# A change to a kernel

A Trainium2 kernel in raw Bass. Each change is traced through the code before it is run; then its result is given, and at the end why.

## The inputs

From the reference program:

~~~python
D_MODEL = 1024
BATCH = 1
SEQ = 512
DEPTH = 1
EXPAND = 2
D_MIX = EXPAND * D_MODEL
HEAD_DIM = 64
D_SSM = D_MIX // 2
D_ATT = D_MIX - D_SSM
H_SSM = D_SSM // HEAD_DIM
H_ATT = D_ATT // HEAD_DIM
SSM_GROUPS = 2
SSM_HPG = H_SSM // SSM_GROUPS
D_STATE = 128
CONV_K = 4
CONV_DIM = D_SSM + 2 * SSM_GROUPS * D_STATE
SSD_CHUNK = 128
DT_MIN = 0.001
DT_MAX = 0.1
ATT_BLOCK = 128
N_EXPERT_GROUPS = 4
EXPERTS_PER_GROUP = 8
N_EXPERTS = N_EXPERT_GROUPS * EXPERTS_PER_GROUP
D_EXPERT = D_MODEL // 4
TOP_K_IN_GROUP = 2
EPS = 1e-6
OFF_Z = 0
OFF_XBC = OFF_Z + D_SSM
OFF_DT = OFF_XBC + CONV_DIM
OFF_Q = OFF_DT + H_SSM
OFF_K = OFF_Q + D_ATT
OFF_V = OFF_K + D_ATT
OFF_F = OFF_V + D_ATT
IN_COLS = OFF_F + H_ATT
kernel_name = "hybrid_ssd_fox_hmoe"
_drawn_inputs = setup_inputs
def setup_inputs(seed: int = 0) -> dict:
    key = jax.random.key(seed)
    ks = jax.random.split(key, 24)
    f32 = jnp.float32
    nrm = lambda k, shp, sc: (jax.random.normal(k, shp, f32) * sc).astype(f32)
    gain = lambda k, shp: 1.0 + 0.05 * jax.random.normal(k, shp, f32)
    dt0 = jnp.exp(jax.random.uniform(ks[5], (DEPTH, H_SSM), f32, np.log(DT_MIN), np.log(DT_MAX)))
    return {
        "x": jax.random.normal(ks[0], (BATCH, SEQ, D_MODEL), f32),
        "norm_mix_w": gain(ks[1], (DEPTH, D_MODEL)),
        "w_in": nrm(ks[2], (DEPTH, D_MODEL, IN_COLS), D_MODEL ** -0.5),
        "conv_w": nrm(ks[3], (DEPTH, CONV_K, CONV_DIM), CONV_K ** -0.5),
        "conv_b": nrm(ks[4], (DEPTH, CONV_DIM), 0.01),
        "dt_bias": dt0 + jnp.log(-jnp.expm1(-dt0)),
        "a_log": jnp.log(jax.random.uniform(ks[6], (DEPTH, H_SSM), f32, 1.0, 16.0)),
        "d_skip": gain(ks[7], (DEPTH, H_SSM)),
        "ssm_norm_w": gain(ks[8], (DEPTH, D_SSM)),
        "q_norm_w": gain(ks[9], (DEPTH, HEAD_DIM)),
        "k_norm_w": gain(ks[10], (DEPTH, HEAD_DIM)),
        "fox_f_bias": 3.0 + 0.5 * jax.random.normal(ks[11], (DEPTH, H_ATT), f32),
        "att_out_norm_w": gain(ks[12], (DEPTH, D_ATT)),
        "w_out": nrm(ks[13], (DEPTH, D_MIX, D_MODEL), D_MIX ** -0.5),
        "norm_ffn_w": gain(ks[14], (DEPTH, D_MODEL)),
        "w_router_group": nrm(ks[15], (DEPTH, D_MODEL, N_EXPERT_GROUPS), D_MODEL ** -0.5),
        "b_router_group": nrm(ks[16], (DEPTH, N_EXPERT_GROUPS), 0.01),
        "w_router_expert": nrm(ks[17], (DEPTH, D_MODEL, N_EXPERTS), D_MODEL ** -0.5),
        "b_router_expert": nrm(ks[18], (DEPTH, N_EXPERTS), 0.01),
        "w_expert_gate": nrm(ks[19], (DEPTH, N_EXPERTS, D_MODEL, D_EXPERT), D_MODEL ** -0.5),
        "w_expert_up": nrm(ks[20], (DEPTH, N_EXPERTS, D_MODEL, D_EXPERT), D_MODEL ** -0.5),
        "w_expert_down": nrm(ks[21], (DEPTH, N_EXPERTS, D_EXPERT, D_MODEL), D_EXPERT ** -0.5),
    }
def setup_inputs(seed=0):
    import zlib
    import numpy as np
    out = dict(_drawn_inputs(seed))
    spreads = {}
    factors = {'conv_b': 4.764, 'b_router_group': 7.827, 'b_router_expert': 6.448}
    for name, (base, spread) in spreads.items():
        noise = np.random.default_rng([zlib.crc32(name.encode()), seed]).standard_normal(out[name].shape)
        drawn = base * np.exp(spread * noise) if base else spread * noise
        out[name] = __import__('jax').numpy.asarray(drawn.astype(out[name].dtype))
    for name, factor in factors.items():
        out[name] = (out[name] * factor).astype(out[name].dtype)
    return out
~~~

## The kernel

This version passes the check below. Parts that the changes do not touch are left out, as marked.

~~~python
from contextlib import ExitStack
import concourse.bass as bass
from concourse import mybir
ALU = mybir.AluOpType
ACT = mybir.ActivationFunctionType
AX = mybir.AxisListType.X
F32 = mybir.dt.float32
F32R = mybir.dt.float32r
BF16 = mybir.dt.bfloat16
I32 = mybir.dt.int32
P = 128
D = 1024
T = 512
TC = T // P
KC = D // P
H = 16
HD = 64
DS = 1024
CONV_K = 4
OFF_Z, OFF_XBC = 0, DS
OFF_DT = OFF_XBC + DS + 512
OFF_Q = OFF_DT + H
OFF_K = OFF_Q + DS
OFF_V = OFF_K + DS
OFF_F = OFF_V + DS
NG, NEG = 4, 8
NE = NG * NEG
DE = 256
EPS = 1e-6
MASKED = -1e30
CAP = 64
NPAIR = NE // 2
ROUNDS = T // CAP
NO_ROW = 4 * T
BLK = 512
RAW = 6
HL = 10
BLOCKS = ([("xbc", 2), ("xbc", 0), ("xbc", 1), ("z", 0), ("z", 1), ("q", 0), ("q", 1), ("k", 0), ("k", 1),
           ("v", 0), ("v", 1), ("so", 0), ("so", 1), ("ao", 0), ("ao", 1)])
NSLOT = len(BLOCKS) * KC
N_XBC, N_Z, N_QK, N_V, N_SO, N_AO, N_END = 0, 12, 20, 36, 44, 52, 60
FEAT = [8, 9, 10, 11, 0, 1, 2, 3, 4, 5, 6, 7]
TRANSPOSED = [n for n in range(12) if FEAT[n] < 10]
T_X, T_QK, T_SY, T_P, T_AY, T_XN, T_END = 8, 18, 34, 42, 106, 114, 122
NU = TC * H
CV_MIX, CV_SSM, CV_ATT, CV_TAP, CV_CB, CV_Q, CV_K, CV_N = 0, 8, 16, 24, 72, 84, 85, 86
def hybrid_layer(nc, x, norm_mix_w, w_in, conv_w, conv_b, dt_bias, a_log, d_skip, ssm_norm_w, q_norm_w, k_norm_w,
                 fox_f_bias, att_out_norm_w, w_out, norm_ffn_w, w_router_group, b_router_group, w_router_expert,
                 b_router_expert, w_expert_gate, w_expert_up, w_expert_down, out):
    x, out, w_in, w_out = x[0], out[0], w_in[0], w_out[0]
    xn_dram = nc.dram_tensor("xn_rows", [T, D], F32).ap()
    slots_dram = nc.dram_tensor("slots", [T * NE, 4], I32).ap()
    slots_by_pos = slots_dram.rearrange("(s e) w -> s (e w)", e=NE)
    with ExitStack() as ctx:
        uid = [0]
        def sb(name, shape, dt=F32, where=ctx):
            return where.enter_context(nc.sbuf_tensor("s_" + name, shape, dt))
        def overlay(name, kbytes, *groups):
            got = {}
            for group in groups:
                with ExitStack() as inner:
                    for n, shape, dt in group:
                        got[n] = sb(n, shape, dt, inner)
            sb(name, [P, kbytes * 256])
            return got
        sems = {}
        def sem(name):
            if name not in sems:
                sems[name] = ctx.enter_context(nc.semaphore(name))
            return sems[name]
        m = {}
        m.update(overlay("region_w", 52,
                         [("raw", [P, RAW, BLK], F32), ("wh", [P, HL, BLK], F32R), ("wl", [P, HL, BLK], F32R)],
                         [("dn1", [P, 2, 2, D], F32), ("gu1", [P, 2, 2, KC, DE], F32)]))
        m.update(overlay("region_qk", 48,
                         [("xin", [P, TC, D], F32), ("hTf", [P, KC, T], F32)],
                         [("qT", [P, KC, T], F32), ("kT", [P, KC, T], F32), ("X", [P, TC, D], F32)],
                         [("ayTh", [P, KC, T], F32R), ("ayTl", [P, KC, T], F32R)],
                         [("xn", [P, TC, D], F32)],
                         [("gu2", [P, 2, 2, KC, DE], F32), ("dn2", [P, 2, 2, D], F32)]))
        m.update(overlay("region_h", 16, [("hTh", [P, KC, T], F32R)], [("ya", [P, TC, D], F32)], [("xnT", [P, KC, T], F32)],
                         [("xg", [P, 2, D], F32), ("xgT", [P, 2, KC, P], F32)]))
        m.update(overlay("region_s", 51,
                         [("hTl", [P, KC, T], F32R), ("Btm", [P, TC, 256], F32), ("BC", [P, 4, T], F32),
                          ("up", [P, 2, T + 3], F32), ("acc", [P, 2, T], F32), ("xs", [P, 2, T], F32), ("dtfT", [P, T // 2], F32)],
                         [("pad_s", [P, 28 * 256], F32), ("dec", [P, 2, BLK], F32), ("M", [P, 2, BLK], F32), ("Xs", [P, DS], F32),
                          ("Hst", [P, DS], F32), ("y", [P, DS], F32), ("yo", [P, BLK], F32), ("cbs", [P, 256], F32)],
                         [("gu0", [P, 2, 2, KC, DE], F32), ("dn0", [P, 2, 2, D], F32)]))
        m.update(overlay("region_t", 14,
                         [("sq", [P, BLK], F32), ("qn", [P, 2, BLK], F32), ("slot_init", [P, 512], I32),
                          ("wdtf", [P, KC, 32], F32), ("cb3", [P, TC, 96], BF16), ("vecs", [CV_N, P], F32)]
                         + [(n, [P, TC, 32], F32) for n in ("u", "ab", "ew", "w1", "rw", "cor", "res")],
                         [("Pe", [P, 3, T], F32), ("PT", [P, 2, T], F32), ("yTf", [P, 2, T], F32)],
                         [("wffn", [P, D], F32), ("lgT", [P, T // 2], F32), ("wr", [P, KC, NG + NE], F32), ("lg", [P, TC, NG + NE], F32),
                          ("gsel", [P, TC, NG, NEG], F32), ("E12", [P, 2, TC, NE], F32), ("t12", [P, 2, TC, NE], F32)]
                         + [(n, [P, TC, NEG], F32) for n in ("sel", "sel2", "oh", "t8")]
                         + [(n, [P, TC, NE], F32) for n in ("occ",)],
# ... lines 98 to 136 left out
        ps = [ctx.enter_context(nc.psum_tensor(f"bank{i}", [P, 512], F32)) for i in range(8)]
        raw, wh, wl = m["raw"], m["wh"], m["wl"]
        xin, hTf, hTh, hTl = m["xin"], m["hTf"], m["hTh"], m["hTl"]
# ... lines 140 to 142 left out
        Pe, PT, yTf = m["Pe"], m["PT"], m["yTf"]
        V = X
# ... lines 145 to 148 left out
        def heads(ap, n=HD):
            return ap.rearrange("p (h d) -> p h d", d=n)
        def over(ap, *shape):
            return ap.unsqueeze(len(ap.shape)).broadcast_to(list(shape))
        def slot_source(i):
            kind, j = BLOCKS[i // KC]
            k = i % KC
            if kind in ("so", "ao"):
                r = (DS if kind == "ao" else 0) + k * P
                return w_out[r:r + P, j * BLK:(j + 1) * BLK]
            c = {"xbc": OFF_XBC, "z": OFF_Z, "q": OFF_Q, "k": OFF_K, "v": OFF_V}[kind] + j * BLK
            return w_in[k * P:(k + 1) * P, c:c + BLK]
        def pass_read(eng, n):
            if n < N_Z:
                eng.wait_ge(sem("up_copied"), n + 1)
            elif n < N_QK:
                eng.wait_ge(sem("z_silu"), n - N_Z + 1)
            elif n < N_V:
                eng.wait_ge(sem("qk_scaled"), n - N_QK + 1)
            elif n < N_SO:
                eng.wait_ge(sem("v_copied"), n - N_V + 1)
            else:
                eng.wait_ge(sem("residual_added"), n - N_SO + 1)
        def slot_read(eng, i):
            b, k = divmod(i, KC)
            if k < KC - 1:
                eng.wait_ge(sem("slot_used"), b * (KC - 1) + k + 1)
            else:
                eng.wait_ge(sem("pass_done"), 4 * b + 4)
        def low_made(eng, what, i):
            eng.wait_ge(sem(f"{what}_low_{'dve' if i % 2 else 'pool'}"), i // 2 + 1)
        def low_part(eng, what, i, low, full, high):
            eng.wait_ge(sem(what + "_high"), i + 1)
            eng.tensor_tensor(low, full, high.bitcast(F32), ALU.subtract)\
                .then_inc(sem(f"{what}_low_{'dve' if i % 2 else 'pool'}"), 1)
        def weight_low(eng, i):
            low_part(eng, "w", i, wl[:, i % HL, :], raw[:, i % RAW, :], wh[:, i % HL, :])
        def input_low(eng, k):
            low_part(eng, "hT", k, hTl[:, k, :], hTf[:, k, :], hTh[:, k, :])
        def output_low(eng, k, group):
            hi, lo = ((hTh, hTl), (m["ayTh"], m["ayTl"]))[group]
            low_part(eng, "yT", group * KC + k, lo[:, k, :], yTf[:, k % 2, :], hi[:, k, :])
        def slots_after(n):
            b, j = divmod(n, 4)
            first = b * KC + HL
            took = range(first, first + KC - 1) if j == 2 else range(first + KC - 1, first + KC) if j == 3 else ()
            return [i for i in took if i < NSLOT]
        def t_read(eng, i):
            if i < T_X:
                eng.wait_ge(sem("hT_scaled"), i + 1)
            elif i < T_QK:
                eng.wait_ge(sem("x_rows"), i - T_X + 1)
            elif i < T_SY:
                eng.wait_ge(sem("qkT_stored"), i - T_QK + 1)
            elif i < T_P:
                eng.wait_ge(sem("yT_scaled"), i - T_SY + 1)
            elif i < T_AY:
                pt_stored(eng, i - T_P)
            elif i < T_XN:
                eng.wait_ge(sem("yT_scaled"), KC + i - T_AY + 1)
            else:
                xnT_stored(eng, i - T_XN)
        def xnT_stored(eng, k):
            eng.wait_ge(sem("xnT_stored_act" if k % 2 == 0 else "xnT_stored_dve"), k // 2 + 1)
        def pt_stored(eng, v):
            eng.wait_ge(sem("pt_stored_act" if v % 2 == 0 else "pt_stored_dve"), v // 2 + 1)
        def tbank(i):
            return ps[2 + i % 2]
        def load_weight_slot(sp, i):
            if i >= RAW:
                low_made(sp, "w", i - RAW)
            sp.dma_start(raw[:, i % RAW, :], slot_source(i)).then_inc(sem(f"raw_in{i % RAW}"), 16)
        def gate_up_buffer(p, r4):
            if isinstance(p, int) and p < 3:
                return p, 2
            return (0, p + 1) if r4 % 2 else (1, p)
        def down_buffer(p, r4):
            if isinstance(p, int) and p < 4:
                return p, 2
            return (0, p - 1) if r4 % 2 else (1, p)
        def load_gate_up(sp, p, b, wrap=False, parts=(0, 1, 2, 3)):
            e = p % NPAIR if wrap else p
            for half in range(2):
                for which, w in ((0, w_expert_gate), (1, w_expert_up)):
                    if 2 * half + which not in parts:
                        continue
                    src = w[0][bass.ds(e + half * NPAIR, 1)].rearrange("e (k p) f -> p (e k) f", p=P)
                    sp.dma_start(m[f"gu{b}"][:, half, which, :, :], src).then_inc(sem(f"gu_in{b}"), 16)
        def load_down(sp, p, b, wrap=False):
            e = p % NPAIR if wrap else p
            for half in range(2):
                src = w_expert_down[0][bass.ds(e + half * NPAIR, 1)].rearrange("e (k p) n -> p (e k) n", p=P)
                sp.dma_start(m[f"dn{b}"][:, half, :, :], src).then_inc(sem(f"dn_in{b}"), 16)
        def load_experts(sp, p, b, free, wrap=False):
            sp.wait_ge(sem("gate_up_done"), free)
            load_gate_up(sp, p, b, wrap)
            sp.wait_ge(sem("down_done"), free)
            load_down(sp, p, b, wrap)
        def experts(eng, expert):
            for r in range(4):
                expert(r, r, first=r < 2)
            with eng.Fori(1, NPAIR // 4) as it:
                for r in range(4):
                    expert(it * 4 + r, r)
            eng.wait_ge(sem("most_known"), 1)
            over_cap = eng.value_load(most_i[0:1, 0:1])
            with eng.If(over_cap > CAP):
                with eng.Fori(NPAIR // 4, ROUNDS * NPAIR // 4) as it:
                    for r in range(4):
                        expert(it * 4 + r, r)
        block = ctx.enter_context(nc.Block())
        @block.sync
        def _(sp):
# ... lines 262 to 279 left out
            for i in range(N_AO // 4 * KC, NSLOT):
                load_weight_slot(sp, i)
            sp.wait_ge(sem("pass_done"), N_AO)
            load_gate_up(sp, 0, 0)
            load_down(sp, 0, 0)
            sp.wait_ge(sem("pv_done"), NU)
            load_down(sp, 2, 2)
            sp.wait_ge(sem("pass_done"), N_AO + 4)
            for i in range(NSLOT - RAW, NSLOT):
                low_made(sp, "w", i)
            load_down(sp, 1, 1)
            sp.wait_ge(sem("pass_done"), N_END)
            load_gate_up(sp, 1, 1)
            for c in range(TC):
# ... lines 294 to 325 left out
        def _(pool):
            count = [0]
            def step():
                count[0] += 1
                return count[0]
# ... lines 331 to 368 left out
            for field in (0, 1, 3):
                for k in range(2):
                    pool.tensor_copy(pay[:, k, :, field], tok[:]).then_inc(sem("tokens_known" if field == 3 and k else "pool_seq"), 1)
                    if field < 3 or k == 0:
                        pool.wait_ge(sem("pool_seq"), step())
# ... lines 374 to 378 left out
            pool.dma_start(slots_dram.rearrange("(p s) w -> p (s w)", p=P), init[:]).then_inc(sem("slots_cleared"), 16)
            def lows(first, end):
                for i in range(first, end, 2):
                    weight_low(pool, i)
            for k in range(0, KC, 2):
                input_low(pool, k)
            def scaled_x(c):
                if c < TC - 1:
                    if c:
                        pool.wait_ge(sem("state_done"), 2 * c)
                    pool.tensor_tensor(heads(Xs[:]), heads(X[:, c, :]), over(dte[:, c, :], P, H, HD), ALU.mult)\
                        .then_inc(sem("x_to_end"), 1)
                if c:
                    pool.wait_ge(sem("gated"), c)
                pool.tensor_tensor(heads(y[:]), heads(X[:, c, :]), over(dskip[:], P, H, HD), ALU.mult)\
                    .then_inc(sem("y_skip"), 1)
            def gate(c):
                pool.wait_ge(sem("y_whole"), 2 * c + 2)
                pool.wait_ge(sem("z_silu"), TC + c + 1)
                pool.tensor_tensor(zs[:, c, :], y[:], zs[:, c, :], ALU.mult).then_inc(sem("gated"), 1)
            lows(0, KC * 5)
            pool.wait_ge(sem("scales_known"), 1)
            pool.wait_ge(sem("x_rows"), 10)
            pool.wait_ge(sem("dskip_in"), 16)
            scaled_x(0)
            lows(KC * 5, KC * 6)
            for c in range(TC - 1):
                gate(c)
                lows(KC * (6 + c), KC * (7 + c))
                scaled_x(c + 1)
            lows(KC * 9, KC * 10)
            gate(TC - 1)
            lows(KC * 10, KC * 11 + HL)
            for k in range(0, KC, 2):
                output_low(pool, k, 0)
            lows(KC * 11 + HL, KC * 13 + HL)
            for k in range(0, KC, 2):
                output_low(pool, k, 1)
            lows(KC * 13 + HL, NSLOT)
            pool.wait_ge(sem("slots_cleared"), 16)
            pool.wait_ge(sem("payload_ready"), 1)
            for k in range(2):
                for c in range(TC):
                    pool.indirect_dma_start(
                        out=slots_dram[:, :], out_offset=bass.IndirectOffsetOnAxis(ap=dest_i[:, k, c:c + 1], axis=0),
# ... lines 424 to 426 left out
            def held(n):
                pool.wait_ge(sem("pool_seq"), n + count[0])
                pool.tensor_tensor(spare[0:1, 0:1], ones[0:1, 0:1], ones[0:1, 0:1], ALU.mult).then_inc(sem("pool_seq"), 1)
# ... lines 430 to 460 left out
            def scatter(p, r4, n):
                j = r4 % 2
                if not isinstance(p, int) or p:
                    pool.wait_ge(sem(f"rows_out{1 - j}"), (p + j) * 8)
                pool.wait_ge(sem("y_scaled_act"), p + 1)
                pool.wait_ge(sem("y_scaled_dve"), p + 1)
                held(n)
                pool.indirect_dma_start(out=out[:, :], out_offset=bass.IndirectOffsetOnAxis(ap=slot[:, r4, 1:2], axis=0),
                                        in_=m["yrow"][:, j, :], in_offset=None, bounds_check=T - 1, oob_is_err=False,
                                        compute_op=ALU.add).then_inc(sem(f"rows_out{j}"), 16)
# ... lines 471 to 499 left out
        def _(act):
            def rstd(total, ln, r, name, scale, width):
                act.activation(ln, total, ACT.Ln, bias=eps[:], scale=1.0 / width).then_inc(sem(name + "_ln"), 1)
                act.wait_ge(sem(name + "_ln"), scale)
                act.activation(r, ln, ACT.Exp, scale=-0.5).then_inc(sem(name + "_rstd"), 1)
# ... lines 505 to 520 left out
            for k in range(KC):
                act.wait_ge(sem("hT_scaled"), k + 1)
                act.activation(hTh[:, k, :], hTf[:, k, :], ACT.Copy).then_inc(sem("hT_high"), 1)
            def high(i):
                act.wait_ge(sem(f"raw_in{i % RAW}"), 16 * (i // RAW + 1))
                if i >= HL:
                    slot_read(act, i - HL)
                act.activation(wh[:, i % HL, :], raw[:, i % RAW, :], ACT.Copy).then_inc(sem("w_high"), 1)
            for i in range(HL):
                high(i)
# ... lines 531 to 536 left out
            def highs_after(n):
                for i in slots_after(n):
                    high(i)
            def silu_x(n):
                act.wait_ge(sem("conv_done"), n + 1)
                f = FEAT[n]
                if f < 8:
                    if n >= 6:
                        act.wait_ge(sem("x_transposed"), n - 2 - 1)
                    dst = xs[:, n % 2, :]
                else:
                    dst = BC[:, f - 8, :]
                act.activation(dst, acc[:, n % 2, :], ACT.Silu).then_inc(sem("x_silu"), 1)
            for n in range(N_XBC, N_Z):
                act.wait_ge(sem("pass_done"), n + 1)
                if n >= 2:
                    act.wait_ge(sem("conv_done"), n - 1)
                act.activation(up[:, n % 2, 3:], ps[n % 2][:], ACT.Copy).then_inc(sem("up_copied"), 1)
                if n:
                    silu_x(n - 1)
# ... lines 557 to 562 left out
            for n in range(N_Z, N_QK):
                i = n - N_Z
                act.wait_ge(sem("pass_done"), n + 1)
                act.activation(zs[:, n % 4, (i // 4) * BLK:(i // 4 + 1) * BLK], ps[n % 2][:], ACT.Silu)\
                    .then_inc(sem("z_silu"), 1)
                highs_after(n)
            def qk_square(i):
                act.wait_ge(sem("pass_done"), N_QK + i + 1)
                if i:
                    act.wait_ge(sem("qk_sum"), i)
                act.activation(m["sq"][:], ps[i % 2][:], ACT.Square).then_inc(sem("qk_squared"), 1)
            def qk_rstd(i):
                act.wait_ge(sem("qk_sum"), i + 1)
                rstd(qss[:, i, :], qss[:, i, :], qr[:, i, :], "qk", i + 1, HD)
            def qk_store(i):
                act.wait_ge(sem("qk_transposed"), i + 1)
                b, c = (i // 4) % 2, i % 4
                dst = (qT if i < 8 else kT)[:, 4 * b:4 * b + 4, c * P:(c + 1) * P]
                src = tbank(T_QK + i)[:].rearrange("p (r t) -> p r t", r=4)
                act.activation(dst, src, ACT.Copy, scale=qkw[:] if i < 8 else 1.0).then_inc(sem("qkT_stored"), 1)
            def decays(c, w):
                act.wait_ge(sem("seg_done"), 4 * c + w + 1)
                if 4 * c + w >= 2:
                    act.wait_ge(sem("m_done"), 4 * c + w - 1)
                for h in range(4 * w, 4 * w + 4):
                    q = (h % 4) * P
                    last = act.activation(dec[:, w % 2, q:q + P], ps[5 + w % 2][:, q:q + P], ACT.Exp, bias=ncum[:, c, h:h + 1])
                last.then_inc(sem("decay_exp"), 1)
            def cb_copy(c):
                act.wait_ge(sem("cb_done"), c + 1)
                if c:
                    act.wait_ge(sem("m_done"), 4 * c)
                act.activation(cbs[:], ps[4][:, 0:256], ACT.Copy).then_inc(sem("cb_copied"), 1)
            def y_square(c):
                act.wait_ge(sem("gated"), c + 1)
                act.activation(Xs[:], zs[:, c, :], ACT.Square, accum_out=yss[:, c:c + 1]).then_inc(sem("y_squared"), 1)
                act.wait_ge(sem("y_squared"), c + 1)
# ... lines 600 to 605 left out
                if i % 4 == 0:
                    cb_copy(i // 4)
                    decays(i // 4, 0)
                    decays(i // 4, 1)
                if i % 4 == 1:
                    decays(i // 4, 2)
                    decays(i // 4, 3)
                highs_after(n)
            qk_store(15)
            for i in range(8):
                n = N_V + i
                act.wait_ge(sem("pass_done"), n + 1)
                if i == 0:
                    act.wait_ge(sem("diag_done"), 4 * TC)
                    act.wait_ge(sem("y_skip"), TC)
                act.activation(V[:, i % 4, (i // 4) * BLK:(i // 4 + 1) * BLK], ps[n % 2][:], ACT.Copy).then_inc(sem("v_copied"), 1)
                highs_after(n)
                if i == 2:
                    for c in range(TC):
                        y_square(c)
                    rstd(yss[:], yln[:], rs_s[:], "y", 1, DS)
            def y_high(k, group):
                act.wait_ge(sem("yT_scaled"), group * KC + k + 1)
                if k == 0:
                    act.wait_ge(sem("pass_done"), N_SO - 1 if group == 0 else N_AO - 1 + 1)
                hi = (hTh, m["ayTh"])[group]
                act.activation(hi[:, k, :], yTf[:, k % 2, :], ACT.Copy).then_inc(sem("yT_high"), 1)
            for k in range(KC):
                y_high(k, 0)
            for n in range(N_SO, N_AO):
                act.wait_ge(sem("pass_done"), n + 1)
                highs_after(n)
            def p_exp(v):
                n = P * (v // H + 1)
                act.wait_ge(sem("max_known"), v + 1)
                if v >= 3:
                    act.wait_ge(sem("p_transposed"), v - 2)
                act.activation(Pe[:, v % 3, 0:n], ps[4 + v % 3][:, 0:n], ACT.Exp, bias=nmax[:, v:v + 1],
                               accum_out=rsum[:, v:v + 1]).then_inc(sem("p_exp"), 1)
            def pt_store(v):
                n = P * (v // H + 1)
                act.wait_ge(sem("p_transposed"), v + 1)
                if v >= 2:
                    act.wait_ge(sem("pv_done"), v - 1)
                act.activation(PT[:, v % 2, 0:n], tbank(T_P + v)[:, 0:n], ACT.Copy).then_inc(sem("pt_stored_act"), 1)
            act.wait_ge(sem("slots_cleared"), 16)
            for v in range(NU + 1):
                if v < NU:
                    p_exp(v)
                if v >= 1 and (v - 1) % 2 == 0:
                    pt_store(v - 1)
            act.preload_act_table_set("natural_log")
# ... lines 658 to 666 left out
            for k in range(KC):
                if k == 0:
                    act.wait_ge(sem("s_done"), NU)
                y_high(k, 1)
            for n in range(N_AO, N_AO + 4):
                act.wait_ge(sem("pass_done"), n + 1)
                highs_after(n)
            act.preload_act_table_set("natural_log")
# ... lines 675 to 687 left out
            for k in range(0, KC, 2):
                act.wait_ge(sem("xn_transposed"), k + 1)
                act.activation(m["xnT"][:, k, :], tbank(T_XN + k)[:], ACT.Copy).then_inc(sem("xnT_stored_act"), 1)
            act.wait_ge(sem("router_done"), 1)
            act.activation(lgT[HD:HD + NG + NE, :], ps[4][HD:HD + NG + NE, 0:T // 2], ACT.Copy).then_inc(sem("logits_copied"), 1)
            act.wait_ge(sem("group_shifted"), 1)
            act.activation(gex[:], gex[:], ACT.Exp).then_inc(sem("group_exp"), 1)
            act.wait_ge(sem("pair_diff"), 1)
            act.activation(e2, e2, ACT.Exp).then_inc(sem("pair_exp"), 1)
            def expert(p, r4, first=False):
                j = r4 % 2
                act.wait_ge(sem("xg_transposed"), p + 1)
                if not first:
                    act.wait_ge(sem("gate_up_done"), p - 1)
                act.activation(m["xgT"][:, j, 0:4, :].rearrange("p k t -> p (k t)"), ps[2][:], ACT.Copy).then_inc(sem("xgT_act"), 1)
                act.wait_ge(sem("gate_up_done"), p + 1)
                if not first or j:
# ... lines 705 to 707 left out
                if not first:
                    act.wait_ge(sem(f"rows_out{j}"), (p - j) * 8)
                act.activation(m["yrow"][:, j, 0:BLK], ps[6][:], ACT.Copy, scale=slot[:, r4, 2:3].bitcast(F32))\
                    .then_inc(sem("y_scaled_act"), 1)
            experts(act, expert)
        @block.tensor
        def _(pe):
# ... lines 715 to 731 left out
            def three(dst, ah, al, bh, bl, start, stop):
                pe.matmul(dst, ah, bh, start=start, stop=False)
                pe.matmul(dst, ah, bl, start=False, stop=False)
                return pe.matmul(dst, al, bh, start=False, stop=stop)
            def one_pass(n):
                b, j = divmod(n, 4)
                kind = BLOCKS[b][0]
                if n >= 2 and n not in (N_AO, N_AO + 1):
                    pass_read(pe, n - 2)
                if n in (N_AO, N_AO + 1):
                    pe.wait_ge(sem("ya_stored"), 6 + n - N_AO + 1)
                hi, lo = (m["ayTh"], m["ayTl"]) if kind == "ao" else (hTh, hTl)
                for k in range(KC):
                    i = b * KC + k
                    if j == 0:
                        low_made(pe, "w", i)
                        if kind == "so":
                            low_made(pe, "yT", k)
                        elif kind == "ao":
                            low_made(pe, "yT", KC + k)
                        elif n == 0:
                            low_made(pe, "hT", k)
                    s = i % HL
                    if kind == "xbc":
                        f = slice(j * P, (j + 1) * P)
                        last = three(ps[n % 2][:], wh[:, s, f], wl[:, s, f], hTh[:, k, :], hTl[:, k, :], k == 0, k == KC - 1)
                    else:
                        t = slice(j * P, (j + 1) * P)
                        last = three(ps[n % 2][:], hi[:, k, t], lo[:, k, t], wh[:, s, :], wl[:, s, :], k == 0, k == KC - 1)
                    if j == 3 and k < KC - 1:
                        last.then_inc(sem("slot_used"), 1)
                last.then_inc(sem("pass_done"), 1)
            def x_transpose(q):
                n = TRANSPOSED[q]
                f = FEAT[n]
                pe.wait_ge(sem("x_silu"), n + 1)
                t_read(pe, T_X + q - 2)
                src = xs[:, n % 2, :] if f < 8 else BC[:, f - 8, :]
                for c in range(TC):
                    last = pe.transpose(tbank(T_X + q)[:, c * P:(c + 1) * P], src[:, c * P:(c + 1) * P], ident[:])
                last.then_inc(sem("x_transposed"), 1)
            def small_sums():
                pe.wait_ge(sem("dtf_copied"), 2)
                for c in range(TC):
                    at = slice(c // 2 * HD, c // 2 * HD + 32)
                    last = pe.transpose(ps[6 + c // 2][:, c % 2 * 32:(c % 2 + 1) * 32], m["dtfT"][at, c % 2 * P:(c % 2 + 1) * P],
                                        ident[at, at])
                last.then_inc(sem("dtf_rows"), 1)
            def small_cums():
                pe.wait_ge(sem("logs_known"), 1)
                pe.wait_ge(sem("const_tri"), 2)
                pe.wait_ge(sem("const_ones"), 1)
                flat = lf[:].rearrange("p c h -> p (c h)")
                pe.matmul(ps[7][:, 0:P], tri[:], flat, start=True, stop=True)
                pe.matmul(ps[7][:, P:2 * P], ones[:], flat, start=True, stop=True).then_inc(sem("cums_done"), 1)
            def small_rows():
                pe.wait_ge(sem("parts_known"), 1)
                pe.wait_ge(sem("const_masks"), 1)
                for c in range(TC):
                    last = pe.transpose(ps[5][0:96, :].bitcast(BF16)[:, c * P:(c + 1) * P], cb3[:, c, :], ident_b[:])
                last.then_inc(sem("crow_done"), 1)
# ... lines 793 to 804 left out
            def seg(c, w):
                v = 4 * c + w
                if v >= 2:
                    pe.wait_ge(sem("decay_exp"), v - 1)
                for h in range(4 * w, 4 * w + 4):
                    dst = ps[5 + w % 2][:, (h % 4) * P:(h % 4 + 1) * P]
                    pe.matmul(dst, hsel[:, h:h + 1].broadcast_to([96, P]), crow[:, c * P:(c + 1) * P], start=True, stop=False)
                    last = pe.matmul(dst, ident_b[:], mask_ssd[:], start=False, stop=True)
                last.then_inc(sem("seg_done"), 1)
# ... lines 814 to 827 left out
            def cb(c):
                if c:
                    pe.wait_ge(sem("state_kept"), 2 * c - 1)
                for g in range(2):
                    last = pe.matmul(ps[4][:, g * P:(g + 1) * P], BC[:, g, c * P:(c + 1) * P], BC[:, 2 + g, c * P:(c + 1) * P],
                                     start=True, stop=True)
                last.then_inc(sem("cb_done"), 1)
            def y_off(c, g):
                if g == 0:
                    pe.wait_ge(sem("cb_copied"), c + 1)
                else:
                    pe.wait_ge(sem("y_off_scaled"), 2 * (c - 1) + 1)
                pe.wait_ge(sem("state_kept"), 2 * (c - 1) + g + 1)
                pe.matmul(ps[4][:], BC[:, 2 + g, c * P:(c + 1) * P], Hst[:, g * BLK:(g + 1) * BLK], start=True, stop=True)\
                    .then_inc(sem("y_off_done"), 1)
            def state(c, g):
                pe.wait_ge(sem("x_to_end"), c + 1)
                if g == 0:
                    if c:
                        pe.wait_ge(sem("y_off_scaled"), 2 * c)
                    else:
                        pe.wait_ge(sem("cb_copied"), 1)
                else:
                    pe.wait_ge(sem("y_diag"), 2 * c + 2)
                pe.matmul(ps[4 if g == 0 else 7][:], Btm[:, c, g * P:(g + 1) * P], Xs[:, g * BLK:(g + 1) * BLK],
                          start=True, stop=True).then_inc(sem("state_done"), 1)
            def qk_transpose(i):
                pe.wait_ge(sem("qk_scaled"), i + 1)
                t_read(pe, T_QK + i - 2)
                for r in range(4):
                    last = pe.transpose(tbank(T_QK + i)[:, r * P:(r + 1) * P], m["qn"][:, i % 2, r * P:(r + 1) * P], ident[:])
                last.then_inc(sem("qk_transposed"), 1)
            pe.wait_ge(sem("crow_copied"), 1)
            for i in range(17):
                if i < 16:
                    one_pass(N_QK + i)
                else:
                    one_pass(N_V)
                if i >= 1:
                    qk_transpose(i - 1)
# ... lines 868 to 880 left out
                if step == 1:
                    if c:
                        y_off(c, 1)
                    diag(c, 2)
                    diag(c, 3)
                if step == 2 and c < TC - 1:
                    state(c, 0)
                    state(c, 1)
                if step == 3 and c < TC - 1:
                    cb(c + 1)
                    seg(c + 1, 0)
                    seg(c + 1, 1)
            for n in range(N_V + 1, N_SO):
                one_pass(n)
            def y_transpose(k, group):
                i = (T_SY, T_AY)[group] + k
                t_read(pe, i - 2)
                src = (zs, ya)[group]
                for c in range(TC):
                    if group == 0:
                        pe.wait_ge(sem("gated"), c + 1)
                    last = pe.transpose(tbank(i)[:, c * P:(c + 1) * P], src[:, c, k * P:(k + 1) * P], ident[:])
                last.then_inc(sem("sy_transposed" if group == 0 else "ay_transposed"), 1)
            for k in range(KC):
                y_transpose(k, 0)
            for n in range(N_SO, N_AO):
                one_pass(n)
            def scores(v):
                qb, h = divmod(v, H)
                n = P * (qb + 1)
                if v >= 3:
                    pe.wait_ge(sem("p_exp"), v - 2)
                r = slice((h % 2) * HD, (h % 2 + 1) * HD)
                s = ps[4 + v % 3]
                pe.matmul(s[:, 0:n], qT[r, h // 2, qb * P:(qb + 1) * P], kT[r, h // 2, 0:n], start=True, stop=False)
                pe.matmul(s[:, 0:n], hsel[:, H + h:H + h + 1].broadcast_to([96, P]), crow[:, 0:n], start=False, stop=True)
                pe.matmul(s[:, qb * P:n], ident_b[:], mask_att[:], start=False, stop=True, skip_group_check=True)\
                    .then_inc(sem("s_done"), 1)
            def p_transpose(v):
                pe.wait_ge(sem("p_exp"), v + 1)
                t_read(pe, T_P + v - 2)
                for kb in range(v // H + 1):
                    last = pe.transpose(tbank(T_P + v)[:, kb * P:(kb + 1) * P], Pe[:, v % 3, kb * P:(kb + 1) * P], ident[:])
                last.then_inc(sem("p_transposed"), 1)
# ... lines 925 to 953 left out
            def router(k):
                xnT_stored(pe, k)
                for half in range(2):
                    last = pe.matmul(ps[4][half * HD:half * HD + NG + NE, 0:T // 2], wr[:, k, :],
                                     m["xnT"][:, k, half * T // 2:(half + 1) * T // 2], start=(k == 0), stop=(k == KC - 1))
                return last
# ... lines 960 to 1029 left out
        def _(dve):
            count = [0]
            def step():
                count[0] += 1
                return count[0]
# ... lines 1035 to 1118 left out
            dve.wait_ge(sem("parts_known"), 1)
            def lows_after(n):
                for i in slots_after(n):
                    if i % 2:
                        weight_low(dve, i)
            def crow_copy():
                dve.wait_ge(sem("crow_done"), 1)
                dve.tensor_copy(crow[:], ps[5][0:96, :].bitcast(BF16)[:, 0:T]).then_inc(sem("crow_copied"), 1)
# ... lines 1127 to 1142 left out
            def x_rows(q):
                dve.wait_ge(sem("x_transposed"), q + 1)
                f = FEAT[TRANSPOSED[q]]
                dst = X[:, :, f * P:(f + 1) * P] if f < 8 else Btm[:, :, (f - 8) * P:(f - 7) * P]
                dve.tensor_copy(dst, tbank(T_X + q)[:].rearrange("p (c t) -> p c t", c=TC)).then_inc(sem("x_rows"), 1)
# ... lines 1148 to 1161 left out
            def qk_sum(i):
                dve.wait_ge(sem("qk_squared"), i + 1)
                dve.tensor_reduce(qss[:, i, :], heads(m["sq"][:]), AX, ALU.add).then_inc(sem("qk_sum"), 1)
            def qk_scale(i):
                dve.wait_ge(sem("qk_rstd"), i + 1)
                if i >= 2:
                    dve.wait_ge(sem("qk_transposed"), i - 1)
                dve.tensor_tensor(heads(m["qn"][:, i % 2, :]), heads(ps[i % 2][:]), over(qr[:, i, :], P, 8, HD), ALU.mult)\
                    .then_inc(sem("qk_scaled"), 1)
            def m_product(c, w):
                v = 4 * c + w
                dve.wait_ge(sem("decay_exp"), v + 1)
                dve.wait_ge(sem("cb_copied"), c + 1)
                if v >= 2:
                    dve.wait_ge(sem("diag_done"), v - 1)
                g = w // 2
                for h in range(4 * w, 4 * w + 4):
                    q = slice((h % 4) * P, (h % 4 + 1) * P)
                    last = dve.scalar_tensor_tensor(out=M[:, w % 2, q], in0=dec[:, w % 2, q], scalar=sp[:, c, h:h + 1],
                                                    in1=cbs[:, g * P:(g + 1) * P], op0=ALU.mult, op1=ALU.mult)
                last.then_inc(sem("m_done"), 1)
# ... lines 1183 to 1196 left out
            def state_keep(c, g):
                cols = slice(g * BLK, (g + 1) * BLK)
                if c:
                    dve.wait_ge(sem("y_off_done"), 2 * (c - 1) + g + 1)
                    dve.tensor_tensor(heads(Hst[:, cols]), heads(Hst[:, cols]), over(etot[:, c, 8 * g:8 * g + 8], P, 8, HD), ALU.mult)\
                        .then_inc(sem("dve_seq"), 1)
                    dve.wait_ge(sem("dve_seq"), step())
                dve.wait_ge(sem("state_done"), 2 * c + g + 1)
                bank = ps[4 if g == 0 else 7][:]
                if c:
                    dve.tensor_tensor(Hst[:, cols], Hst[:, cols], bank, ALU.add).then_inc(sem("state_kept"), 1)
                else:
                    dve.tensor_copy(Hst[:, cols], bank).then_inc(sem("state_kept"), 1)
                dve.wait_ge(sem("state_kept"), 2 * c + g + 1)
            for i in range(16):
# ... lines 1212 to 1218 left out
                    m_product(c, 2)
                    m_product(c, 3)
                    y_add(c, 0)
                if i % 4 == 2:
                    y_add(c, 1)
                if i % 4 == 3 and c < TC - 1:
                    state_keep(c, 0)
                    state_keep(c, 1)
                lows_after(N_QK + i)
            for n in range(N_V, N_SO):
                lows_after(n)
            def yT_scale(k, group):
                dve.wait_ge(sem("sy_transposed" if group == 0 else "ay_transposed"), k + 1)
                if k >= 2:
                    low_made(dve, "yT", group * KC + k - 2)
                col = (CV_SSM, CV_ATT)[group] + k
                dve.tensor_scalar(yTf[:, k % 2, :], tbank((T_SY, T_AY)[group] + k)[:], cvec[:, col:col + 1], None, ALU.mult)\
                    .then_inc(sem("yT_scaled"), 1)
            def add_residual(i):
                n = N_SO + i
                dve.wait_ge(sem("pass_done"), n + 1)
                r = rs_s if i < 8 else rs_a
                dst = zs[:, i % 4, (i // 4 % 2) * BLK:(i // 4 % 2 + 1) * BLK]
                dve.scalar_tensor_tensor(out=dst, in0=ps[n % 2][:], scalar=r[:, i % 4:i % 4 + 1], in1=dst, op0=ALU.mult, op1=ALU.add)\
                    .then_inc(sem("residual_added"), 1)
                lows_after(n)
            def transposed_output(group):
                for k in range(KC + 1):
                    if k < KC:
                        yT_scale(k, group)
                    if k % 2 == 0 and k:
                        output_low(dve, k - 1, group)
            transposed_output(0)
            dve.wait_ge(sem("residual_in"), 16)
            dve.wait_ge(sem("y_rstd"), 1)
            for i in range(8):
                add_residual(i)
            def row_max(v):
                n = P * (v // H + 1)
                dve.wait_ge(sem("s_done"), v + 1)
                dve.tensor_reduce(nmax[:, v:v + 1], ps[4 + v % 3][:, 0:n], AX, ALU.max, negate=True).then_inc(sem("max_known"), 1)
            def pt_store(v):
                n = P * (v // H + 1)
                dve.wait_ge(sem("p_transposed"), v + 1)
                if v >= 2:
                    dve.wait_ge(sem("pv_done"), v - 1)
                dve.tensor_copy(PT[:, v % 2, 0:n], tbank(T_P + v)[:, 0:n]).then_inc(sem("pt_stored_dve"), 1)
            def ya_store(w):
                qb, g = divmod(w, 2)
                dve.wait_ge(sem("pv_done"), 8 * w + 8)
                dve.reciprocal(rinv[:, 8 * w:8 * w + 8], rsum[:, 8 * w:8 * w + 8]).then_inc(sem("dve_seq"), 1)
                dve.wait_ge(sem("dve_seq"), step())
                if w == 0:
                    dve.wait_ge(sem("pass_done"), N_AO)
                dve.tensor_tensor(heads(ya[:, qb, g * BLK:(g + 1) * BLK]), heads(ps[w % 2][:]), over(rinv[:, 8 * w:8 * w + 8], P, 8, HD),
                                  ALU.mult).then_inc(sem("ya_stored"), 1)
            for v in range(NU + 4):
                if v < NU:
                    row_max(v)
                if 1 <= v <= NU and (v - 1) % 2 == 1:
                    pt_store(v - 1)
                if v >= 4 and (v - 4) % 8 == 7:
                    ya_store((v - 4) // 8)
            transposed_output(1)
            dve.wait_ge(sem("ya_rstd"), 1)
            dve.wait_ge(sem("residual_added"), 8)
            for i in range(8, 16):
                add_residual(i)
            dve.wait_ge(sem("f_rstd"), 1)
            dve.wait_ge(sem("wffn_in"), 16)
            dve.wait_ge(sem("residual_added"), 16)
            for c in range(TC):
                dve.scalar_tensor_tensor(out=xn[:, c, :], in0=zs[:, c, :], scalar=rf[:, c:c + 1], in1=m["wffn"][:], op0=ALU.mult,
# ... lines 1292 to 1304 left out
            def first_max(vals, top, at, tmp, n):
                dve.tensor_reduce(top, vals, AX, ALU.max).then_inc(sem("dve_seq"), 1)
                dve.wait_ge(sem("dve_seq"), step())
                dve.tensor_tensor(tmp, vals, over(top, P, TC, n), ALU.is_lt).then_inc(sem("dve_seq"), 1)
                dve.wait_ge(sem("dve_seq"), step())
                dve.scalar_tensor_tensor(out=tmp, in0=tmp, scalar=float(NE), in1=iota[:, 0:n].unsqueeze(1).broadcast_to([P, TC, n]),
                                         op0=ALU.mult, op1=ALU.add).then_inc(sem("dve_seq"), 1)
                dve.wait_ge(sem("dve_seq"), step())
                dve.tensor_reduce(at, tmp, AX, ALU.min).then_inc(sem("dve_seq"), 1)
                dve.wait_ge(sem("dve_seq"), step())
            def one_hot(dst, at, n):
                dve.tensor_tensor(dst, iota[:, 0:n].unsqueeze(1).broadcast_to([P, TC, n]), over(at, P, TC, n), ALU.is_equal)\
                    .then_inc(sem("dve_seq"), 1)
                dve.wait_ge(sem("dve_seq"), step())
# ... lines 1319 to 1393 left out
_INS = ["x", "norm_mix_w", "w_in", "conv_w", "conv_b", "dt_bias", "a_log", "d_skip", "ssm_norm_w", "q_norm_w", "k_norm_w",
        "fox_f_bias", "att_out_norm_w", "w_out", "norm_ffn_w", "w_router_group", "b_router_group", "w_router_expert",
        "b_router_expert", "w_expert_gate", "w_expert_up", "w_expert_down"]
def kernel(**inputs):
# ... lines 1398 to 1403 left out
    for name in _INS:
        a = _np.ascontiguousarray(inputs[name])
        arrays[f"in_{name}_dram"] = a
        args.append(nc.dram_tensor(f"in_{name}_dram", a.shape, _mybir.dt.from_np(a.dtype), kind="ExternalInput").ap())
    args.append(nc.dram_tensor("out_0_dram", (1, T, D), _mybir.dt.float32, kind="ExternalOutput").ap())
# ... lines 1409 to 1412 left out
~~~

## The check

Each version is built for the chip and then run in the instruction-level simulator with its race detector on. The run must end, and the outputs must be finite and agree with the reference within bounds. A version can fail by a data race, a semaphore race, a deadlock, NaN or inf, wrong values, a read of memory that it has not written, or a refusal by the build. The simulator fills memory that was never written with NaN and refuses most reads of bytes that still belong to an earlier tile.

## Change 1, to the kernel above

~~~diff
--- before.py
+++ after.py
@@ -85,6 +85,7 @@
                           ("up", [P, 2, T + 3], F32), ("acc", [P, 2, T], F32), ("xs", [P, 2, T], F32), ("dtfT", [P, T // 2], F32)],
                          [("pad_s", [P, 28 * 256], F32), ("dec", [P, 2, BLK], F32), ("M", [P, 2, BLK], F32), ("Xs", [P, DS], F32),
                           ("Hst", [P, DS], F32), ("y", [P, DS], F32), ("yo", [P, BLK], F32), ("cbs", [P, 256], F32)],
+                         [("pad_y", [P, 16 * 256], F32), ("syTh", [P, KC, T], F32R), ("syTl", [P, KC, T], F32R)],
                          [("gu0", [P, 2, 2, KC, DE], F32), ("dn0", [P, 2, 2, D], F32)]))
         m.update(overlay("region_t", 14,
                          [("sq", [P, BLK], F32), ("qn", [P, 2, BLK], F32), ("slot_init", [P, 512], I32),
@@ -186,7 +187,7 @@
         def input_low(eng, k):
             low_part(eng, "hT", k, hTl[:, k, :], hTf[:, k, :], hTh[:, k, :])
         def output_low(eng, k, group):
-            hi, lo = ((hTh, hTl), (m["ayTh"], m["ayTl"]))[group]
+            hi, lo = ((m["syTh"], m["syTl"]), (m["ayTh"], m["ayTl"]))[group]
             low_part(eng, "yT", group * KC + k, lo[:, k, :], yTf[:, k % 2, :], hi[:, k, :])
         def slots_after(n):
             b, j = divmod(n, 4)
@@ -408,10 +409,10 @@
                 scaled_x(c + 1)
             lows(KC * 9, KC * 10)
             gate(TC - 1)
-            lows(KC * 10, KC * 11 + HL)
+            lows(KC * 10, KC * 10 + HL)
             for k in range(0, KC, 2):
                 output_low(pool, k, 0)
-            lows(KC * 11 + HL, KC * 13 + HL)
+            lows(KC * 10 + HL, KC * 13 + HL)
             for k in range(0, KC, 2):
                 output_low(pool, k, 1)
             lows(KC * 13 + HL, NSLOT)
@@ -612,6 +613,14 @@
                     decays(i // 4, 3)
                 highs_after(n)
             qk_store(15)
+            def y_high(k, group):
+                act.wait_ge(sem("yT_scaled"), group * KC + k + 1)
+                if k == 0:
+                    act.wait_ge(sem("gated"), TC)
+                    if group:
+                        act.wait_ge(sem("pass_done"), N_AO)
+                hi = (m["syTh"], m["ayTh"])[group]
+                act.activation(hi[:, k, :], yTf[:, k % 2, :], ACT.Copy).then_inc(sem("yT_high"), 1)
             for i in range(8):
                 n = N_V + i
                 act.wait_ge(sem("pass_done"), n + 1)
@@ -624,14 +633,9 @@
                     for c in range(TC):
                         y_square(c)
                     rstd(yss[:], yln[:], rs_s[:], "y", 1, DS)
-            def y_high(k, group):
-                act.wait_ge(sem("yT_scaled"), group * KC + k + 1)
-                if k == 0:
-                    act.wait_ge(sem("pass_done"), N_SO - 1 if group == 0 else N_AO - 1 + 1)
-                hi = (hTh, m["ayTh"])[group]
-                act.activation(hi[:, k, :], yTf[:, k % 2, :], ACT.Copy).then_inc(sem("yT_high"), 1)
-            for k in range(KC):
-                y_high(k, 0)
+                if 3 <= i < 7:
+                    y_high(2 * i - 6, 0)
+                    y_high(2 * i - 5, 0)
             for n in range(N_SO, N_AO):
                 act.wait_ge(sem("pass_done"), n + 1)
                 highs_after(n)
@@ -740,7 +744,7 @@
                     pass_read(pe, n - 2)
                 if n in (N_AO, N_AO + 1):
                     pe.wait_ge(sem("ya_stored"), 6 + n - N_AO + 1)
-                hi, lo = (m["ayTh"], m["ayTl"]) if kind == "ao" else (hTh, hTl)
+                hi, lo = {"ao": (m["ayTh"], m["ayTl"]), "so": (m["syTh"], m["syTl"])}.get(kind, (hTh, hTl))
                 for k in range(KC):
                     i = b * KC + k
                     if j == 0:
@@ -890,8 +894,6 @@
                     cb(c + 1)
                     seg(c + 1, 0)
                     seg(c + 1, 1)
-            for n in range(N_V + 1, N_SO):
-                one_pass(n)
             def y_transpose(k, group):
                 i = (T_SY, T_AY)[group] + k
                 t_read(pe, i - 2)
@@ -901,8 +903,12 @@
                         pe.wait_ge(sem("gated"), c + 1)
                     last = pe.transpose(tbank(i)[:, c * P:(c + 1) * P], src[:, c, k * P:(k + 1) * P], ident[:])
                 last.then_inc(sem("sy_transposed" if group == 0 else "ay_transposed"), 1)
-            for k in range(KC):
-                y_transpose(k, 0)
+            for n in range(N_V + 1, N_SO):
+                one_pass(n)
+                i = n - N_V
+                if 3 <= i < 7:
+                    y_transpose(2 * i - 6, 0)
+                    y_transpose(2 * i - 5, 0)
             for n in range(N_SO, N_AO):
                 one_pass(n)
             def scores(v):
@@ -1225,8 +1231,6 @@
                     state_keep(c, 0)
                     state_keep(c, 1)
                 lows_after(N_QK + i)
-            for n in range(N_V, N_SO):
-                lows_after(n)
             def yT_scale(k, group):
                 dve.wait_ge(sem("sy_transposed" if group == 0 else "ay_transposed"), k + 1)
                 if k >= 2:
@@ -1234,6 +1238,16 @@
                 col = (CV_SSM, CV_ATT)[group] + k
                 dve.tensor_scalar(yTf[:, k % 2, :], tbank((T_SY, T_AY)[group] + k)[:], cvec[:, col:col + 1], None, ALU.mult)\
                     .then_inc(sem("yT_scaled"), 1)
+            for n in range(N_V, N_SO):
+                lows_after(n)
+                i = n - N_V
+                if 3 <= i < 7:
+                    yT_scale(2 * i - 6, 0)
+                    if i > 3:
+                        output_low(dve, 2 * i - 7, 0)
+                    yT_scale(2 * i - 5, 0)
+                if i == 7:
+                    output_low(dve, KC - 1, 0)
             def add_residual(i):
                 n = N_SO + i
                 dve.wait_ge(sem("pass_done"), n + 1)
@@ -1242,13 +1256,6 @@
                 dve.scalar_tensor_tensor(out=dst, in0=ps[n % 2][:], scalar=r[:, i % 4:i % 4 + 1], in1=dst, op0=ALU.mult, op1=ALU.add)\
                     .then_inc(sem("residual_added"), 1)
                 lows_after(n)
-            def transposed_output(group):
-                for k in range(KC + 1):
-                    if k < KC:
-                        yT_scale(k, group)
-                    if k % 2 == 0 and k:
-                        output_low(dve, k - 1, group)
-            transposed_output(0)
             dve.wait_ge(sem("residual_in"), 16)
             dve.wait_ge(sem("y_rstd"), 1)
             for i in range(8):
@@ -1279,7 +1286,11 @@
                     pt_store(v - 1)
                 if v >= 4 and (v - 4) % 8 == 7:
                     ya_store((v - 4) // 8)
-            transposed_output(1)
+            for k in range(KC + 1):
+                if k < KC:
+                    yT_scale(k, 1)
+                if k % 2 == 0 and k:
+                    output_low(dve, k - 1, 1)
             dve.wait_ge(sem("ya_rstd"), 1)
             dve.wait_ge(sem("residual_added"), 8)
             for i in range(8, 16):
~~~

### Trace

1. The diff, hunk by hunk.
 - `region_s` gains the group `pad_y`, `syTh`, `syTl`.
 - `output_low` group 0 now uses `syTh`/`syTl` instead of `hTh`/`hTl`.
 - Pool order: `lows(80, 90)`, then four `output_low(pool, k, 0)`, then `lows(90, 114)`. Before, it was `lows(80, 98)` first.
 - ACT: `y_high` moves above the V loop, waits `gated` at k == 0, and is called in pairs at i = 3..6.
 - PE: `one_pass` selects `syTh`/`syTl` for "so".
 - PE: `y_transpose` pairs are placed after passes 39..42, in banks 2 and 3.
 - DVE: `yT_scale` and `output_low` are interleaved with `lows_after` at i = 3..7. `transposed_output` goes, and its group 1 form is inlined.

2. Space and overlap in `region_s` (51 KiB). `pad_y` takes 16 KiB, `syTh` 8*512*4 = 16 KiB, `syTl` 16 KiB, so 48 KiB fits. `syTh` lies at 16-32 KiB, over `Btm`, `BC` and `dec`. `syTl` lies at 32-48 KiB, over `M`, `Xs`, `Hst` and `y`. `hTl` at 0-16 KiB stays intact for the V passes. The operands keep the F32R SBUF form of the old ones.

3. Are the old tenants finished before `syTh` and `syTl` are written? `y_high(0, 0)` waits `gated` >= 4. `gate(3)` waits `y_whole` >= 8, which is fed from the parts of chunk 3 (the bodies of `diag` and `y_add` are left out). `Xs` is scratch for `y_square` at ACT i == 2. ACT waits each `y_squared` before reaching i == 3, and every low write waits `yT_high`. The printed chain orders these accesses.

4. Is `gu0`/`dn0` loaded over live `syT` data? SP waits `pass_done` >= `N_AO` = 52 before `load_gate_up(sp, 0, 0)` and `load_down(sp, 0, 0)`. Passes 44..51 are the only PE readers, so this closes.

5. `yTf` reuse. `yT_scale(2)` waits `yT_low_pool` >= 1, and `yT_scale(3)` waits `yT_low_dve` >= 1, which `output_low(dve, 1, 0)` provides just before it. Each low waits its high, so both readers have finished. Transpose banks: `y_transpose(0)` waits `qkT_stored` >= 15, k = 1 waits 16, and k = 2 waits `yT_scaled` >= 1. These alternate over banks 2 and 3 correctly.

6. First trip, i = 3 (n = 39). PE runs pass 39, then waits `gated` >= 4. Pool reaches `gate(3)` after `lows(72, 80)`. Highs up to 81 were issued by ACT at n = 34 and 35, so that does not block. At ACT i = 2, `slots_after(38)` is 82..88. `high(88)` needs raw 88, whose load needs low 82. Pool makes that in `lows(80, 90)`, before any `output_low`. The slots of block 9 are released by pass 39, which precedes the transposes on PE. ACT then issues `high(89)` at i = 3, followed by `y_high(0)` and `y_high(1)`. Pool completes low 88 and goes on to `output_low(pool, 0, 0)`. This trip runs.

7. Middle trips, i = 4 and 5. `slots_after(40)` and `slots_after(41)` are empty. DVE does scale 2, low 1, scale 3, then scale 4, low 3, scale 5. ACT does highs 2,3 and then 4,5. Pool does lows 0, 2 and 4 on `yT_high` >= 1, 3 and 5. After ACT's i = 5, `yT_high` stands at 6. Pool's next instruction is `output_low(pool, 6, 0)`, which waits `yT_high` >= 7.

8. Last ACT trip, i = 6 (n = 42, b = 10, j = 2). `first` = 10*8 + 10 = 90, so `slots_after(42)` is `range(90, 97)`, that is 90..96. In ACT's body `highs_after(n)` comes before `if 3 <= i < 7: y_high(2 * i - 6, 0)`. ACT must therefore issue `high(90)` through `high(96)` before `y_high(6, 0)`.

9. Can those seven highs proceed? The `wh` slots wait on `slot_used` for slots 80..86, which pass 43 provides. PE reaches pass 43 after `y_transpose(6)` and `y_transpose(7)`, which need `yT_scaled` >= 5 and >= 6. Both are met by DVE at i = 5, and pass 43 needs only `v_copied` >= 6. So the `slot_used` waits pass. For the raw data, `load_weight_slot` runs `low_made(sp, "w", i - RAW)`. Slots 90..95 need lows 84..89, which exist: even ones from pool's `lows(80, 90)`, odd ones from DVE.

10. Slot 96 is different. Its load needs `low_made(sp, "w", 90)`: 90 is even, so `w_low_pool` >= 46. Pool makes even lows only; 0..88 give 45 increments, and low 90 is the 46th. Is low 90 issued before pool's `output_low(pool, 6, 0)`? The first call ends as `lows(80, 90)`, exclusive of 90, and low 90 heads the next call `lows(KC * 10 + HL, KC * 13 + HL)`, after all four group 0 `output_low` calls. It is not.

11. The cycle is then complete:
 - ACT at `high(96)` waits `raw_in0` >= 16*17.
 - SP, before loading slot 96 into raw buffer 0, waits `w_low_pool` >= 46.
 - Pool, before low 90, waits `yT_high` >= 7 in `output_low(pool, 6, 0)`.
 - `yT_high` 7 comes only from ACT's `y_high(6, 0)`, behind `high(96)`.
 
 Can another party break it? DVE makes odd weight lows only, and ACT alone increments `yT_high`. The raw ring has six slots, so slot 96 cannot be held anywhere else. SP's loads of slots below 104 are in left-out lines, but the printed loader carries the wait. The old order issued `lows(80, 98)` first, so low 90 did not depend on `yT_high`.

12. Remaining places. DVE at i = 6 does lows 91, 93 and 95, which need `w_high` up to 96, meaning `high(95)`; that is reached. It then does scale 6, low 5 and scale 7, and stops at `output_low(dve, 7, 0)` for `yT_high` >= 8. PE stops at pass 44, whose first steps can use the early lows but which needs `yT_low_pool` >= 4 at k = 6 and low 90 at its third slot. Group 1 keeps its previous order, with the added `gated` wait already satisfied.

13. Weighing. The overlay, the `yTf` reuse and the bank alternation are ordered by printed waits, and no earlier race was found. The wait cycle of step 11 comes from fixed program order on ACT, SP and pool, and holds on every schedule. The forecast is a hang during the last V passes.

Verdict before the run: it deadlocks (chance of passing: 4 in 100).

### Result

The version deadlocked.

~~~text
DeadlockException: Deadlock detected!
simulate(): machine quiescent with 19 timeline(s) still parked — deadlock:
  core 0 I-1898: parked on SemWait { wait: SyncWait { sync_type: semaphore, id: 106, ant_name: Some("raw_in0"), wait_mode: sem_ge_imm, wait_value: Some(272), wait_reg: None }, receive_overhead_ns: 4 }
  core 0 I-254: parked on SemWait { wait: SyncWait { sync_type: semaphore, id: 112, ant_name: Some("w_low_pool"), wait_mode: sem_ge_imm, wait_value: Some(46), wait_reg: None }, receive_overhead_ns: 0 }
  core 0 I-4331: parked on SemWait { wait: SyncWait { sync_type: semaphore, id: 112, ant_name: Some("w_low_pool"), wait_mode: sem_ge_imm, wait_value: Some(46), wait_reg: None }, receive_overhead_ns: 12 }
  core 0 I-673: parked on SemWait { wait: SyncWait { sync_type: semaphore, id: 156, ant_name: Some("yT_high"), wait_mode: sem_ge_imm, wait_value: Some(7), wait_reg: None }, receive_overhead_ns: 35 }
[cut]
~~~

## Trying a fix

Steps 10 and 11 found it: `raw_in0` 272 is 16*17 at `high(96)`, `w_low_pool` 46 is low 90, and `yT_high` 7 is pool's `output_low(pool, 6, 0)`. The message is cut. Pool must make lows 90 to 96 after group 0's low 4 and before its low 6.

~~~diff
--- before.py
+++ after.py
@@ -411,7 +411,9 @@
             gate(TC - 1)
             lows(KC * 10, KC * 10 + HL)
-            for k in range(0, KC, 2):
+            for k in range(0, KC - 2, 2):
                 output_low(pool, k, 0)
-            lows(KC * 10 + HL, KC * 13 + HL)
+            lows(KC * 10 + HL, KC * 11 + HL)
+            output_low(pool, KC - 2, 0)
+            lows(KC * 11 + HL, KC * 13 + HL)
             for k in range(0, KC, 2):
                 output_low(pool, k, 1)
~~~

Pool's low 90 now needs only `high(90)`, which follows `y_high(5, 0)` and the slot releases of pass 43. SP can load slot 96, ACT passes `high(96)`, and `y_high(6, 0)` frees pool's last group 0 low. Lows 90 to 96 need no later high. Weight lows keep their order and counts, and no space is added. The remaining risk is a race over `region_s` or `zs` in left-out lines; it weighs little. Chance of passing: 86 in 100.

The patched version passed the check.

The run confirms the cycle is gone and no race, hang or wrong value follows in the simulator; the patched version was not run on a chip. The patch cures the fault and keeps the whole change. "after group 0's low 4 and before its low 6" is stricter than the code: of the weight lows only low 90 has to precede low 6, and of pool's own group 0 lows it needs none past low 2 (DVE's low 3 is needed too, because `yT_scale(5, 0)` waits for it). The forecast's risk rested on left-out lines.

## Why change 1 failed

The deciding rule is that an engine's program order holds a later increment behind an unmet wait; it comes from the code and the message. Before the change, ACT issued highs 90 to 97 ahead of every group 0 `y_high`, and pool ran `lows(KC * 10, KC * 11 + HL)` before any of its own group 0 output lows. The Trainium skill's page on debugging hangs names an unsatisfiable set of waits as a cause, so a chip would hang too (not run).

The trace in hindsight. The forecast of a hang was right, and steps 8 to 11 decided it.

Step 12 is false where DVE "stops at `output_low(dve, 7, 0)`". At `i` = 7, `lows_after(43)` comes first: b = 10, j = 3 gives slot 97, which is odd. `weight_low(dve, 97)` therefore waits `w_high` >= 98, while only 96 highs were issued. The cycle does not depend on this.

Step 3 rested partly on the left-out `diag` and `y_add`. Step 11 assumed that the left-out SP loads use the printed loader, and the message supports this. The patched version keeps the overlay and the `gated` wait, so its pass supports step 3 in the simulator.

To carry over. When work that waits on another engine is moved between ring refills, count each engine's program order up to the refill that depends on that work, and include the loader's wait RAW slots back.
